# A change to a kernel

A Trainium2 kernel in raw Bass. Each change is traced through the code before it is run; then its result is given, and at the end why.

## The inputs

From the reference program:

~~~python
D_MODEL = 1024
BATCH = 1
SEQ = 512
DEPTH = 1
MIX_WIDTH = D_MODEL
SB_WIDTH = D_MODEL // 2
SB_HEADS = 8
SB_HEAD_DIM = SB_WIDTH // SB_HEADS
POOL_WIDTH = MIX_WIDTH - SB_WIDTH
POOL_WINDOWS = (2, 4, 8, 16)
POOL_GROUPS = len(POOL_WINDOWS)
POOL_GROUP_DIM = POOL_WIDTH // POOL_GROUPS
IN_WIDTH = 3 * SB_WIDTH + POOL_WIDTH
D_FF = -(-8 * D_MODEL // (3 * 256)) * 256
Q_BLOCK = 128
N_MOD = 6
EPS = 1e-6
CHUNK = 64
SSD_EXPAND = 2
SSD_INNER = SSD_EXPAND * D_MODEL
SSD_HEAD_DIM = 64
SSD_HEADS = SSD_INNER // SSD_HEAD_DIM
SSD_GROUPS = 4
SSD_HPG = SSD_HEADS // SSD_GROUPS
SSD_STATE = 128
SSD_CONV = 4
SSD_XBC = SSD_INNER + 2 * SSD_GROUPS * SSD_STATE
SCONV_DIM = D_MODEL
SCONV_K = 3
FFN_HIDDEN = ((8 * D_MODEL + 767) // 768) * 256
IN_SIZES = (SSD_INNER, SSD_XBC, SSD_HEADS, SCONV_DIM, SCONV_DIM, SCONV_DIM, D_MODEL, D_MODEL)
IN_DIM = sum(IN_SIZES)
IN_SPLITS = tuple(int(v) for v in np.cumsum(IN_SIZES)[:-1])
_drawn_inputs = setup_inputs
def setup_inputs(seed=0):
    out = dict(first_inputs(seed))
    for name, value in second_inputs(seed + 1).items():
        if name != "x":
            out[name + "_2"] = value
    return out
def setup_inputs(seed=0):
    import zlib
    import numpy as np
    out = dict(_drawn_inputs(seed))
    spreads = {}
    factors = {'b_cond': 2.863, 'ssd_conv_b_2': 8.0, 'ssd_norm_w_2': 2.842, 'norm_ffn_w_2': 2.799}
    for name, (base, spread) in spreads.items():
        noise = np.random.default_rng([zlib.crc32(name.encode()), seed]).standard_normal(out[name].shape)
        drawn = base * np.exp(spread * noise) if base else spread * noise
        out[name] = __import__('jax').numpy.asarray(drawn.astype(out[name].dtype))
    for name, factor in factors.items():
        out[name] = (out[name] * factor).astype(out[name].dtype)
    return out
~~~

## The kernel

This version passes the check below. Parts that the changes do not touch are left out, as marked.

~~~python
from contextlib import ExitStack
import concourse.bass as bass
from concourse import mybir
F32 = mybir.dt.float32
F32R = mybir.dt.float32r
ALU = mybir.AluOpType
ACT = mybir.ActivationFunctionType
P = 128
T = 512
D = 1024
KT = D // P
FT = 2816 // P
NCH = T // P
EPS = 1e-6
RING = 4
R0 = 4
LEAD = 3
# ... lines 18 to 20 left out
NZ = 1280
PARTS = [(T, NZ - T, [(1, 512), (3, 896), (2, 1024)]), (0, T, [(0, 0)])]
GROUPS = 4
BY_POOL = (1, 3)
HALF = (slice(0, T // 2), slice(T // 2, T))
# ... lines 26 to 34 stand in the diff
U_GU2, U_DN2, U_END = 212, 256, 288
STEPS = 2 * KT
BESIDE = {0: ("sc", 2), 1: ("sc", 3), 2: ("sc", 4), 3: ("bc", 1), 4: ("sc", 5), 5: ("sc", 6), 6: ("sc", 7), 7: ("bc", 2),
          8: ("pj", 0), 9: ("pj", 1), 10: ("pj", 2), 11: ("bc", 3), 12: ("pj", 3), 13: ("pj", 4), 14: ("pj", 5), 15: ("pj", 6)}
PARTS_OF = {"sc": ("c", "x", "b"), "bc": ("B", "C"), "pj": ("gb", "pj")}
def beside(kind, m):
# ... lines 41 to 75 left out
V, NV = {}, 0
for _n, _k in _VECS:
    V[_n] = NV
# ... lines 79 to 81 left out
C, NC = {}, 0
# ... lines 83 to 85 left out
def hybrid_blocks(nc, w8, w22, wcond, wdt, wpool, vecs, cons, atts, sels, xin, out):
    ctx = ExitStack()
    def sb(name, shape, dt=F32, stack=ctx):
        return stack.enter_context(nc.sbuf_tensor(name, shape, dt))
    def sem(name):
        return ctx.enter_context(nc.semaphore(name))
    with ctx:
        con = sb("con", [P, NC])
        abc_a = sb("abc_a", [P, 2, T])
        vec = sb("vec", [P, NV])
# ... lines 96 to 101 left out
        whi = sb("whi", [P, RING, 1024], F32R)
        wlo = sb("wlo", [P, RING, 1024], F32R)
        rr = sb("rr", [P, T])
        sq = sb("sq", [P, 2, T])
        ssum = sb("ssum", [P, T])
        cvec = sb("cvec", [P, KT])
        mod = sb("mod", [P, 48])
        amix = sb("amix", [P, KT])
# ... lines 110 to 112 left out
        halves = sb("halves", [P, 32])
        def region(build):
            with ExitStack() as s:
                return build(lambda name, shape, dt=F32, stack=s: sb(name, shape, dt, stack))
# ... lines 117 to 136 stand in the diff
            t.update(h2h=a("h2h", [P, KT, T], F32R), h2l=a("h2l", [P, KT, T], F32R), fh1=a("fh1", [P, FT, T], F32R),
                     fl1=a("fl1", [P, FT, T], F32R), hth=a("hth", [P, RING, T // 2]))
            with ExitStack() as s:
                t.update(sqx=a("sqx", [P, KT, T // 2], F32, s))
            t.update(sg1=a("sg1", [P, 2, T]), ff1=a("ff1", [P, 2, T]))
# ... lines 142 to 157 left out
        def phase_e(a):
# ... lines 159 to 184 left out
            t.update(eab=a("eab", [P, T]), yb=a("yb", [P, T]), gz=a("gz", [P, T]), abc_b=a("abc_b", [P, 2, T]))
            return t.values()
        (x_re, h3h, h3l, yh, vh, vl, cb, pr, cv, yl, yy, mh, ml, sga, ta, sgb, dt, dte, da, dta, ea, atok, toend, dec, cbm,
         btok, atg, xr, cx, th, xs, xdt, xde, seg, st, wdth, wdtl, eab, yb, gz, abc_b) = region(phase_e)
        PR = ctx.enter_context(nc.psum_tensor("PR", [P, 4, T], F32))
        AX = ctx.enter_context(nc.psum_tensor("AX", [P, 4, T], F32))
# ... lines 191 to 210 stand in the diff
        mix_ready, sg_ready, ff_ready, fh_ready, fl_ready = map(
            sem, ("mix_ready", "sg_ready", "ff_ready", "fh_ready", "fl_ready"))
        c_ready, pr_ready, cstep, cv_ready, vh_ready, vl_ready, sgb_ready, mrg_ready = map(
            sem, ("c_ready", "pr_ready", "cstep", "cv_ready", "vh_ready", "vl_ready", "sgb_ready", "mrg_ready"))
        xr_ready, tap, conv_ready, bc_ready, dt_done, dt_v, dt_a, acum_done, atok_ready = map(
            sem, ("xr_ready", "tap", "conv_ready", "bc_ready", "dt_done", "dt_v", "dt_a", "acum_done", "atok_ready"))
        cb_done, btr_done, rows_done, rows_ready, cbm_ready, btok_ready = map(
            sem, ("cb_done", "btr_done", "rows_done", "rows_ready", "cbm_ready", "btok_ready"))
        rows_kept = sem("rows_kept")
        abc_in = [sem(f"abc_in{j}") for j in range(2)]
        th_ready, xs_ready, xtr_done, xdt_ready, xde_ready, seg_ready, ex_ready, sc_ready = map(
            sem, ("th_ready", "xs_ready", "xtr_done", "xdt_ready", "xde_ready", "seg_ready", "ex_ready",
                  "sc_ready"))
        eab_ready, stp_done, st_step, y_done, yb_ready, yo_ready, y2_ready = map(
            sem, ("eab_ready", "stp_done", "st_step", "y_done", "yb_ready", "yo_ready", "y2_ready"))
        thz_ready, sz_ready, yv_ready, vsq_ready, yy_ready = map(
            sem, ("thz_ready", "sz_ready", "yv_ready", "vsq_ready", "yy_ready"))
        yh_ready, yl_ready, sga_ready, ta_ready, mh_ready, ml_ready = map(
            sem, ("yh_ready", "yl_ready", "sga_ready", "ta_ready", "mh_ready", "ml_ready"))
        block = ctx.enter_context(nc.Block())
        def con_(name, lo=0, n=P, rows=P):
            return con[0:rows, C[name] + lo:C[name] + lo + n]
# ... lines 233 to 240 left out
        def freed(name):
            kind, m = name
            if kind in ("B", "C", "xs"):
                return xr_ready, CONVS.index(name) + 1
            return {"c": c_ready, "x": pr_ready, "b": cv_ready, "gb": sgb_ready, "pj": mrg_ready, "z": sz_ready,
                    "ga": sga_ready, "A0": ta_ready}[kind], m + 1
# ... lines 247 to 252 stand in the diff
            if k in POOL_L:
                return hl_pool, len(BY_POOL) + len(POOL_L) * q + POOL_L.index(k) + 1
            return hl_ready, KT - len(BY_POOL) + (KT - len(POOL_L)) * q + k + 1 - sum(b < k for b in POOL_L)
        def r_half(q):
            return AX[:, (2, 0)[q % 2], HALF[q % 2]]
# ... lines 258 to 262 left out
        def spread(ap, shape):
            return ap.unsqueeze(len(ap.shape)).broadcast_to(shape)
        @block.sync
        def _(sp):
            def load_unit(u, j, src):
                if not isinstance(u, int) or u >= RING:
# ... lines 269 to 276 stand in the diff
                return w8[bass.ds(u, 1), :, :].rearrange("a p n -> (a p) n")
            def stream(first, end, at=0):
                with sp.Fori(0, (end - first) // RING) as i:
                    for j in range(RING):
                        load_unit(RING * i + (first + j), j, w8_at(RING * i + (first + j - at)))
            def down(first, block0):
                with sp.Fori(0, KT) as i:
# ... lines 284 to 307 stand in the diff
                load_cond(16 + j, j)
            for h in range(HEADS - 1):
                for u in (2 * h + 8, 2 * h + 9):
                    if u < U_OUT:
                        load_in(u)
# ... lines 313 to 319 left out
            sp.dma_start(wdtr[:, :, :], wdt[:, :, :]).then_inc(s_wdt, 16)
            down(U_DN1, 0)
            def load_rows(s):
                if s >= 2:
                    sp.wait_ge(seg_ready, 2 * s - 2)
                    sp.wait_ge(eab_ready, s - 1)
# ... lines 326 to 345 left out
            sp.wait_ge(s_keep, 16)
            sp.dma_start(x_re[:, :, :], x_keep[:, :, :]).then_inc(s_back, 16)
            stream(U_WO + RING, U_DN2, 32)
            down(U_DN2, KT)
            for k in range(KT):
                sp.wait_ge(out_ready, k + 1)
                sp.dma_start(out[:, k, :], outT[:, k, :]).then_inc(s_out, 16)
            sp.wait_ge(s_out, 16 * KT)
        @block.gpsimd
        def _(pool):
            def lo(i, c, parts=2):
                j, n = c % RING, 1024 // parts
                pool.wait_ge(hi_ready, RING * i + (c + 1))
                for a in range(0, 1024, n):
                    ins = pool.tensor_tensor(wlo[:, j, a:a + n], raw[:, j, a:a + n], whi[:, j, a:a + n], ALU.subtract)
                ins.then_inc(lo_ready, 1)
            def units(first, end):
# ... lines 363 to 380 stand in the diff
            h_lows(0, h2h, h2l)
            h_lows(1, h2h, h2l)
            units(U_GU1 + 4, U_SC)
            for u in range(U_SC, U_SC + 4):
                lo(0, u, parts=4)
# ... lines 386 to 391 left out
        def _(pe):
            def banks(taken, nb=4):
                n = len(taken)
                def wait(i, j):
                    it, pos = (i, j - nb) if j >= nb else (i - 1, j - nb + n)
                    s, base = taken[pos]
                    each = sum(r[0] is s for r in taken)
# ... lines 399 to 404 left out
            def unit(u, j, oh, ol, k0, n, bank, first=True, last=True, each=None, order=None):
                pe.wait_ge(hi_ready, u + 1)
                for i, k in enumerate(order or range(n)):
                    if each is not None:
                        pe.wait_ge(*each(k))
                    w = slice(k * P, (k + 1) * P)
                    pe.matmul(bank, whi[:, j, w], oh[:, k0 + k, :], start=first and i == 0, stop=False)
                    pe.matmul(bank, whi[:, j, w], ol[:, k0 + k, :], start=False, stop=False)
                pe.wait_ge(lo_ready, u + 1)
                for i, k in enumerate(order or range(n)):
                    mm = pe.matmul(bank, wlo[:, j, k * P:(k + 1) * P], oh[:, k0 + k, :], start=False,
                                   stop=last and i == n - 1)
                mm.then_inc(unit_used, 1)
# ... lines 418 to 422 left out
            def mix_sum(q, v):
                pe.wait_ge(vacc, v)
                pe.matmul(AX[:, 0, HALF[q % 2]], con_("ones"), ssum[:, HALF[q % 2]], start=True, stop=True).then_inc(ss_ready, 1)
# ... lines 426 to 430 left out
            def sumsq(first):
                for k in range(KT):
                    pe.wait_ge(sq_ready, first + k + 1)
                    mm = pe.matmul(AX[:, 0, :], con_("ones"), sq[:, k % 2, :], start=k == 0, stop=k == KT - 1)
                    mm.then_inc(sq_used, 1)
            def sum_once(n):
# ... lines 437 to 458 stand in the diff
                    pe.wait_ge(vtok_ready, p)
                if p >= 2:
                    pe.wait_ge(pooll_ready, p - 1)
                for c in range(NCH):
                    mm = pe.transpose(PR[:, 2, c * P:(c + 1) * P], vT[:, c * P:(c + 1) * P], con_("ident"))
# ... lines 464 to 470 stand in the diff
                for n, (_, _, blocks) in enumerate(PARTS):
# ... lines 472 to 482 stand in the diff
                    for part, ready in ((sph, sph_ready), (spl, spl_ready)):
                        pe.wait_ge(ready, 2 * h + n + 1)
                        for j, c in blocks:
                            mm = pe.matmul(AXf[:, c:c + T - j * P], late[:, 2, :], part[:, c:c + T - j * P],
                                           start=False, stop=part is spl and j == NCH - 1, skip_group_check=True)
# ... lines 488 to 491 left out
                    mm.then_inc(cum_done, 1)
            def values(h):
                p, e = h // 2, h % 2
                pe.wait_ge(w_ready, 2 * h + 2)
                pe.wait_ge(vtok_ready, p + 1)
                if e == 0 and p >= 1:
                    pe.wait_ge(mixl_ready, p)
                for j in range(NCH):
                    c = KCOL[j]
                    mm = pe.matmul(AX[64 * e:64 * e + 64, 3, j * P:T], vtok[:, p % 2, j, 64 * e:64 * e + 64],
                                   pw[:, c:c + T - j * P], start=j == 0, stop=j == NCH - 1, skip_group_check=True)
                mm.then_inc(pv_done, 1)
# ... lines 504 to 516 stand in the diff
                units = [QKVU.index(name) for name in BETWEEN[h]]
                in_unit(units[0])
                later_keys(h)
                for u in units[1:]:
                    in_unit(u)
# ... lines 522 to 534 left out
            for m in range(4):
# ... lines 536 to 541 left out
                unit(U_OUT + m, m, mixh, mixl, 0, KT, PR[:, m, :], order=OUT_K,
                     each=(lambda k: (mixl_ready, k + 1) if k < 4 else (pooll_ready, k - 3)) if m == 0 else None)
# ... lines 544 to 577 left out
            def gate_up(first, first_u, hh, hl, ready, gate_taken, up_taken):
                wait = banks([gate_taken, up_taken] * 2)
                with pe.Fori(first, FT // 2) as i:
                    for j in range(4):
                        wait(i, j)
                        unit(4 * i + (first_u + j), j, hh, hl, 0, KT, PR[:, j, :],
                             each=ready if j == 0 else None)
# ... lines 585 to 616 left out
            def mixed(name, oh=None, ol=None, k0=0, each=None):
                kind, m = name
# ... lines 619 to 653 left out
            def dt_running():
# ... lines 655 to 659 left out
                for c in range(NCH):
                    mm = pe.matmul(AX[0:32, 0, c * P:(c + 1) * P], da[:, c, :], con_("upto"), start=True, stop=True,
                                   skip_group_check=True)
# ... lines 663 to 754 left out
            with pe.Fori(0, 2) as i:
                for j in range(4):
                    wait(i, j)
                    unit(4 * i + (U_WO + j), j, mh, ml, 0, KT, PR[:, j, :],
                         each=(lambda k: (ml_ready, k + 1)) if j == 0 else None)
# ... lines 760 to 764 left out
        def _(act):
            def hi(i, per, c):
                j = c % RING
                if not isinstance(i, int) or per * i + c >= RING:
                    act.wait_ge(unit_used, per * i + (c - RING + 1))
                act.wait_ge(raw_in[j], (per // RING * 16) * i + 16 * (c // RING + 1))
                act.activation(whi[:, j, :], raw[:, j, :], ACT.Copy).then_inc(hi_ready, 1)
# ... lines 772 to 777 left out
            def rms(n, ready, count, width=D, bank=0, c=slice(0, T), dst=None):
                if dst is None:
                    act.preload_act_table_set("natural_log_exp_and_others")
                    dst = rr[:, :]
                act.wait_ge(ready, count)
                act.activation(dst, AX[:, bank, c], ACT.Ln, bias=vec_("eps", 0), scale=1.0 / width).then_inc(ln_ready, 1)
                act.wait_ge(ln_ready, n)
                act.activation(dst, dst, ACT.Exp, scale=-0.5).then_inc(r_ready, 1)
# ... lines 786 to 795 left out
            def split_half(q, hh, ks, shift=None):
                for k in ks:
                    act.wait_ge(ht_ready, KT + KT * q + k + 1)
                    h, dst = hth[:, k % RING, :], hh[:, k, HALF[q % 2]]
                    if shift is None:
# ... lines 801 to 841 stand in the diff
                    ins = act.activation(vT[:, :], PR[:, u % 2, :], ACT.Copy)
                else:
                    if p >= 1:
# ... lines 845 to 847 left out
                    ins = act.activation(padA[:, 16:], PR[:, u % 2, :], ACT.Copy)
                ins.then_inc(qkvu_ready, 1)
            def v_tok(p):
                act.wait_ge(vtr_done, p + 1)
                if p >= 2:
                    act.wait_ge(pv_done, 2 * p - 2)
                act.activation(vtok[:, p % 2, :, :].rearrange("p a b -> p (a b)"), PR[:, 2, :], ACT.Copy).then_inc(
                    vtok_ready, 1)
# ... lines 856 to 862 stand in the diff
                    act.wait_ge(az_ready, k)
                    act.activation(az[:, cols], az[:, cols], ACT.Exp, scale=-1.0).then_inc(e_ready, 1)
                    act.wait_ge(e_ready, k)
                    act.activation(az[:, cols], az[:, cols], ACT.Ln, bias=1.0).then_inc(l_ready, 1)
                for n, (c, w, _) in enumerate(PARTS):
                    act.wait_ge(sp_ready, 2 * h + n + 1)
                    if h >= 1:
                        act.wait_ge(cum_done, 2 * h)
                    act.activation(sph[:, c:c + w], sp_[:, c:c + w], ACT.Copy).then_inc(sph_ready, 1)
            def weights(h):
                for n, (c, w, _) in enumerate(PARTS):
                    act.wait_ge(cum_done, 2 * h + n + 1)
                    if h >= 1:
                        act.wait_ge(pv_done, h)
                    act.activation(pw[:, c:c + w], AXf[:, c:c + w], ACT.Exp).then_inc(w_ready, 1)
# ... lines 878 to 880 left out
            def pool_high(g):
                act.wait_ge(pooly_done, g + 1)
                act.activation(mixh[:, 4 + g, :], PR[:, 2, :], ACT.Copy, scale=vec_("pool_scale", g)).then_inc(
                    poolh_ready, 1)
# ... lines 885 to 890 stand in the diff
                soft(h)
                if h == 0:
                    v_tok(0)
# ... lines 894 to 1009 left out
            def silu(name):
                kind, g = name
# ... lines 1012 to 1014 left out
            def part(name):
                kind, m = name
# ... lines 1017 to 1068 left out
            for s in range(STEPS):
# ... lines 1070 to 1087 left out
                for e in range(2):
                    half = slice(64 * e, 64 * e + 64)
                    ins = act.activation(eab[half, :], abc(s)[half, e, :], ACT.Exp)
# ... lines 1091 to 1128 left out
            with act.Fori(0, 2) as i:
                for j in range(4):
# ... lines 1131 to 1133 left out
                    act.activation(tile(h4h, 4 * i + j), ht4[:, j, :], ACT.Copy).then_inc(hh_ready, 1)
# ... lines 1135 to 1147 left out
            rms(15, ss_ready, 10)
        @block.vector
        def _(dve):
# ... lines 1151 to 1172 stand in the diff
                def full(k):
                    if k >= RING:
                        dve.wait_ge(*h_low(q, k - RING))
                    elif q >= 1:
                        dve.wait_ge(*h_low(q - 1, k + RING))
                    dve.scalar_tensor_tensor(hth[:, k % RING, :], x[:, k, c], scale(k), r_half(q), ALU.mult,
                                             ALU.mult).then_inc(ht_ready, 1)
                full(0)
                for k in range(KT):
                    if k + 1 < KT:
                        full(k + 1)
                    if k not in POOL_L:
                        dve.wait_ge(hh_ready, KT + KT * q + k + 1)
                        if shift is None:
                            ins = dve.tensor_tensor(hl[:, k, c], hth[:, k % RING, :], hh[:, k, c], ALU.subtract)
                        else:
                            ins = dve.scalar_tensor_tensor(hl[:, k, c], hth[:, k % RING, :], shift(k), hh[:, k, c],
                                                           ALU.add, ALU.subtract)
                        ins.then_inc(hl_ready, 1)
                    beside(k)
            def half_x(q, mix, gate, beside=lambda k: None):
                c = HALF[q % 2]
                dve.wait_ge(r_ready, 2 * q + 2)
                def residual(k):
                    dve.wait_ge(upd_ready, KT * q + k + 1)
                    dve.tensor_tensor(x[:, k, c], x[:, k, c], step_half(q, k), ALU.add).then_inc(res_ready, 1)
# ... lines 1199 to 1202 left out
                                             ALU.mult).then_inc(upd_ready, 1)
                    if k > 0:
                        residual(k - 1)
                    beside(k)
# ... lines 1207 to 1220 stand in the diff
                dve.sem_inc(s, R0)
# ... lines 1222 to 1238 stand in the diff
                        dve.wait_ge(cum_done, 2 * h)
                    dve.scalar_tensor_tensor(sp_[:, c:c + w], AXf[:, c:c + w], 0.0, az[:, c:c + w], ALU.max,
                                             ALU.add).then_inc(sp_ready, 1)
                for n, (c, w, _) in enumerate(PARTS):
                    dve.wait_ge(sph_ready, 2 * h + n + 1)
                    dve.tensor_tensor(spl[:, c:c + w], sp_[:, c:c + w], sph[:, c:c + w], ALU.subtract).then_inc(
                        spl_ready, 1)
            def pool_step(ins):
                counts["pool"] += 1
                ins.then_inc(pstep, 1)
            def pooling(g):
                dve.wait_ge(qkvu_ready, nth("u", g) + 1)
                src = padA
                for s in range(g + 1):
                    dst, w = (padB, padC)[s % 2], 1 << s
                    pool_step(dve.tensor_tensor(dst[:, 16:], src[:, 16:], src[:, 16 - w:16 - w + T], ALU.add))
                    dve.wait_ge(pstep, counts["pool"])
                    src = dst
# ... lines 1257 to 1262 left out
                dve.tensor_tensor(pooled[:, 0:16], pfix[:, :], padA[:, 16:32], ALU.subtract).then_inc(pooled_ready, 1)
            def pool_low(g):
                dve.wait_ge(poolh_ready, g + 1)
                dve.scalar_tensor_tensor(mixl[:, 4 + g, :], PR[:, 2, :], vec_("pool_scale", g), mixh[:, 4 + g, :],
                                         ALU.mult, ALU.subtract).then_inc(pooll_ready, 1)
# ... lines 1268 to 1273 stand in the diff
                    pool_low((h - 3) // 2)
                if h in (2, 4, 6):
                    pair_low(h // 2 - 1)
                if h == 7:
                    pool_low(2)
# ... lines 1279 to 1285 stand in the diff
            pool_low(3)
            dve.wait_ge(msum_done, 6)
            dve.tensor_tensor(mod[:, 16:48], PR[:, 3, 16:48], cols("b_cond", 16, 32), ALU.add).then_inc(mod_ready, 1)
            def accumulate(i, per, c, slot, first, v0):
                dve.wait_ge(msq_ready, per * i + (first + c + 1))
                dve.wait_ge(vacc, per * i + (v0 + c))
                dve.tensor_tensor(ssum[:, :], ssum[:, :], sq[:, slot, :], ALU.add).then_inc(vacc, 1)
            def add_piece(pieces, n, first, v0):
# ... lines 1294 to 1296 left out
                dve.tensor_tensor(ssum[:, c], ssum[:, c], sq[:, n % 2, 0:c.stop - c.start], ALU.add).then_inc(vacc, 1)
# ... lines 1298 to 1361 left out
            def conv4(name):
                kind, m = name
# ... lines 1364 to 1374 left out
            def part(name):
                kind, m = name
# ... lines 1377 to 1451 left out
            for s in range(STEPS):
# ... lines 1453 to 1478 left out
                for e in range(2):
                    for c in range(NCH):
                        ins = dve.tensor_scalar(seg[:, e, c, :], abc(s)[:, e, c * P:(c + 1) * P],
# ... lines 1482 to 1550 left out
def kernel(**inputs):
# ... lines 1552 to 1562 left out
    s_b, s_c, s_x, g_a, g_b = (tiles(w2[:, s:s + 1024]) for s in range(5152, 10272, 1024))
# ... lines 1564 to 1578 left out
    wpool = np.ascontiguousarray(a["w_pool"][0].transpose(1, 0, 2))
    def column(v):
        return np.asarray(v).reshape(-1, P).T
    cols = [column(a["c"]), column(a["b_cond"]), column(a["g_mix_pre"]), column(a["g_mix_post"]), column(a["g_ffn_pre"]),
# ... lines 1583 to 1587 left out
    vecs = np.ascontiguousarray(np.concatenate(cols, axis=1))
# ... lines 1589 to 1591 left out
    atts = np.stack([i == j, np.where(i >= j, -2.0 ** 100, 0.0), -1.0 * (i >= j), -np.ones((P, P))], axis=1).astype(np.float32)
# ... lines 1593 to 1596 left out
    cons = np.concatenate([np.ones((P, P)), i > j, i <= j, i == j, inv], axis=1).astype(np.float32)
# ... lines 1598 to 1607 left out
~~~

## The check

Each version is built for the chip and then run in the instruction-level simulator with its race detector on. The run must end, and the outputs must be finite and agree with the reference within bounds. A version can fail by a data race, a semaphore race, a deadlock, NaN or inf, wrong values, a read of memory that it has not written, or a refusal by the build. The simulator fills memory that was never written with NaN and refuses most reads of bytes that still belong to an earlier tile.

## Change 1, to the kernel above

~~~diff
--- before.py
+++ after.py
@@ -26,9 +26,13 @@
 POOL_L = (5, 7)
 DOWN_K = [(0, 6), (6, 6), (12, 5), (17, 5)]
 QKVU = ["q0", "k0", "v0", "q1", "k1", "v1", "u0", "q2", "k2", "v2", "u1", "q3", "k3", "v3", "u2", "u3"]
+FIRST_COND = (8, 0, 9, 1, 2, 3, 4, 5, 6, 7, 10, 11, 12, 13, 14, 15)
+DIRECT = (8, 9)
 BETWEEN = [("q1", "k1"), ("v1", "u0"), ("q2", "k2"), ("v2", "u1"), ("q3", "k3"), ("v3",), ("u2",), ("u3",)]
 def nth(kind, p):
     return QKVU.index(f"{kind}{p}")
+def lows(u):
+    return sum(name[0] in "qk" for name in QKVU[:u + 1])
 OUT_K = (0, 1, 2, 4, 5, 6, 7, 3)
 U_IN, U_OUT, U_GU1, U_DN1 = 0, 16, 24, 68
 U_SC, U_WO = 100, 204
@@ -117,20 +121,24 @@
         def phase_a(a):
             with ExitStack() as s:
                 t = dict(mix1=a("mix1", [P, KT, T], F32, s))
-            t.update(h1h=a("h1h", [P, KT, T], F32R), h1l=a("h1l", [P, KT, T], F32R), mixh=a("mixh", [P, KT, T], F32R),
+            t.update(h1h=a("h1h", [P, KT, T], F32R), h1l=a("h1l", [P, KT, T], F32R))
+            with ExitStack() as s:
+                t.update(xn=a("xn", [P, KT, T], F32, s))
+            t.update(mixh=a("mixh", [P, KT, T], F32R),
                      mixl=a("mixl", [P, KT, T], F32R), cond=a("cond", [P, RING, 1024]), macc=a("macc", [P, 2, 1024]),
                      att=a("att", [P, 4, P]), late=a("late", [P, 4, P], F32R))
             with ExitStack() as s:
                 t.update(az=a("az", [P, NZ], F32, s), sp_=a("sp", [P, NZ], F32, s))
             t.update(sph=a("sph", [P, NZ], F32R), spl=a("spl", [P, NZ], F32R))
-            t.update(qT=a("qT", [P, 2, T]), kT=a("kT", [P, 2, T]), vT=a("vT", [P, T]), vtok=a("vtok", [P, 2, NCH, P]),
+            t.update(qh=a("qh", [P, 2, T], F32R), kh=a("kh", [P, 2, T], F32R), vT=a("vT", [P, T]), vtok=a("vtok", [P, 2, NCH, P]),
                      pw=a("pw", [P, NZ]),
                      padA=a("padA", [P, 16 + T]), padB=a("padB", [P, 16 + T]), padC=a("padC", [P, 16 + T]),
-                     pooled=a("pooled", [P, T]), wp=a("wp", [P, 4, P]), ht1=a("ht1", [P, RING, T]),
+                     pooled=a("pooled", [P, T]), wp=a("wp", [P, 4, P]))
+            t.update(ql=a("ql", [P, 2, T], F32R), kl=a("kl", [P, 2, T], F32R),
                      pfix=a("pfix", [P, 16]))
             return t.values()
-        (mix1, h1h, h1l, mixh, mixl, cond, macc, att, late, az, sp_, sph, spl, qT, kT, vT, vtok, pw, padA, padB, padC, pooled, wp,
-         ht1, pfix) = region(phase_a)
+        (mix1, h1h, h1l, xn, mixh, mixl, cond, macc, att, late, az, sp_, sph, spl, qh, kh, vT, vtok, pw, padA, padB, padC, pooled, wp,
+         ql, kl, pfix) = region(phase_a)
         def phase_f(a):
             with ExitStack() as s:
                 t = dict(mix2=a("mix2", [P, KT, T], F32, s))
@@ -191,20 +199,23 @@
         AXf = AX[:, :, :].rearrange("p a b -> p (a b)")
         raw_in = [sem(f"raw_in{j}") for j in range(RING)]
         cond_in = [sem(f"cond_in{j}") for j in range(RING)]
-        s_con, s_x, s_wdt, s_out, out_ready = map(sem, ("s_con", "s_x", "s_wdt", "s_out", "out_ready"))
+        s_vec, s_con, s_att, s_wp, s_sel, s_x, s_wdt, s_out, out_ready = map(
+            sem, ("s_vec", "s_con", "s_att", "s_wp", "s_sel", "s_x", "s_wdt", "s_out", "out_ready"))
         s_keep, s_back, wd_zero, dtt_ready, dtr_done = map(sem, ("s_keep", "s_back", "wd_zero", "dtt_ready", "dtr_done"))
         hi_ready, lo_ready, unit_used, cond_used = map(sem, ("hi_ready", "lo_ready", "unit_used", "cond_used"))
-        cvec_ready, mod_ready, msum_done = map(sem, ("cvec_ready", "mod_ready", "msum_done"))
+        cvec_ready, mod_ready, msum_done, full_ready, direct_used = map(
+            sem, ("cvec_ready", "mod_ready", "msum_done", "full_ready", "direct_used"))
         sq_ready, sq_used, ss_ready, ln_ready, r_ready = map(sem, ("sq_ready", "sq_used", "ss_ready", "ln_ready", "r_ready"))
         msq_ready, vacc = map(sem, ("msq_ready", "vacc"))
         half_done, sqx_ready, sqx_done = map(sem, ("half_done", "sqx_ready", "sqx_done"))
         ht_ready, hs_ready, hh_ready, hl_ready, hl_pool, upd_ready, res_ready = map(
             sem, ("ht_ready", "hs_ready", "hh_ready", "hl_ready", "hl_pool", "upd_ready", "res_ready"))
         qkvu_ready, vtr_done, vtok_ready = map(sem, ("qkvu_ready", "vtr_done", "vtok_ready"))
+        qkl_ready = sem("qkl_ready")
         late_ready, z_done, az_ready, e_ready, l_ready, sp_ready, sph_ready, spl_ready = map(
             sem, ("late_ready", "z_done", "az_ready", "e_ready", "l_ready", "sp_ready", "sph_ready", "spl_ready"))
-        cum_done, w_ready, pv_done, mixh_ready, mixl_ready = map(
-            sem, ("cum_done", "w_ready", "pv_done", "mixh_ready", "mixl_ready"))
+        mask_done, cum_done, w_ready, pv_done, mixh_ready, mixl_ready = map(
+            sem, ("mask_done", "cum_done", "w_ready", "pv_done", "mixh_ready", "mixl_ready"))
         pad_zero, pstep, pooled_ready, pooly_done, poolh_ready, pooll_ready = map(
             sem, ("pad_zero", "pstep", "pooled_ready", "pooly_done", "poolh_ready", "pooll_ready"))
         gs_ready, us_ready = map(sem, ("gs_ready", "us_ready"))
@@ -247,6 +258,13 @@
         def bank(name):
             kind, m = name
             return PR[:, SUMS.index(("A0", m) if kind == "A1" else name) % 4, :]
+        def cond_at(n):
+            at = FIRST_COND.index(n) if n < 2 * KT else n
+            return at % RING, at // RING + 1
+        def cond_taken(n):
+            if n in DIRECT:
+                return direct_used, DIRECT.index(n) + 1
+            return cond_used, n + 1 - sum(d < n for d in DIRECT)
         def lo_part(n, k):
             return shared(hl_ready, hl_pool, n, k)
         def h_low(q, k):
@@ -269,8 +287,12 @@
                     sp.wait_ge(lo_ready, u - (RING - 1))
                 sp.dma_start(raw[:, j, 0:src.shape[-1]], src).then_inc(raw_in[j], 16)
             def load_cond(n, j):
-                if not isinstance(n, int) or n >= RING:
-                    sp.wait_ge(cond_used, n - (RING - 1))
+                if n >= 2 * KT + RING:
+                    sp.wait_ge(*cond_taken(n - RING))
+                elif n >= 2 * KT:
+                    sp.wait_ge(*cond_taken(FIRST_COND[n - RING]))
+                elif FIRST_COND.index(n) >= RING:
+                    sp.wait_ge(*cond_taken(FIRST_COND[FIRST_COND.index(n) - RING]))
                 sp.dma_start(cond[:, j, :], wcond[bass.ds(n, 1), :, :].rearrange("a p n -> (a p) n")).then_inc(
                     cond_in[j], 16)
             def w8_at(u):
@@ -284,24 +306,20 @@
                     for j, (k0, n) in enumerate(DOWN_K):
                         load_unit(RING * i + (first + j), j,
                                   w22[bass.ds(i + block0, 1), :, k0 * P:(k0 + n) * P].rearrange("a p n -> (a p) n"))
-            sp.dma_start(vec[:, :], vecs[:, :]).then_inc(s_con, 16)
+            sp.dma_start(vec[:, :], vecs[:, :]).then_inc(s_vec, 16)
+            sp.dma_start(con[:, :], cons[:, :]).then_inc(s_con, 16)
+            for at in range(RING):
+                load_cond(FIRST_COND[at], at)
             sp.dma_start(x[:, :, :], xin[:, :, :]).then_inc(s_x, 16)
-            sp.dma_start(con[:, :], cons[:, :]).then_inc(s_con, 16)
-            sp.dma_start(att[:, :, :], atts[:, :, :]).then_inc(s_con, 16)
-            for n in range(RING):
-                load_cond(n, n)
-            with sp.Fori(0, 2) as i:
-                for j in range(RING):
-                    load_cond(RING * i + (RING + j), j)
+            for at in range(RING, 2 * KT):
+                load_cond(FIRST_COND[at], at % RING)
             def load_in(u):
                 kind, p = QKVU[u]
                 load_unit(u, u % RING, w8_at(4 * int(p) + "qkvu".index(kind)))
-            load_in(0)
-            for n in range(12, 16):
-                load_cond(n, n % RING)
-            for u in range(1, RING):
+            for u in range(RING):
                 load_in(u)
-            sp.dma_start(wp[:, :, :], wpool[:, :, :]).then_inc(s_con, 16)
+            sp.dma_start(att[:, :, :], atts[:, :, :]).then_inc(s_att, 16)
+            sp.dma_start(wp[:, :, :], wpool[:, :, :]).then_inc(s_wp, 16)
             for u in range(RING, 2 * RING):
                 load_in(u)
             for j in range(RING):
@@ -363,18 +381,19 @@
                 with pool.Fori(0, (end - first) // RING) as i:
                     for j in range(RING):
                         lo(i, first + j)
-            def lo_parts(n, ht, hh, hl):
-                for k in BY_POOL:
-                    pool.wait_ge(hh_ready, KT * n + k + 1)
-                    pool.tensor_tensor(hl[:, k, :], ht[:, k % RING, :], hh[:, k, :], ALU.subtract).then_inc(hl_pool, 1)
+            def lo_part_first(k):
+                pool.wait_ge(full_ready, k + 1)
+                pool.tensor_tensor(h1l[:, k, :], xn[:, k, :], h1h[:, k, :], ALU.subtract).then_inc(hl_pool, 1)
             def h_lows(q, hh, hl):
                 c = HALF[q % 2]
                 for k in POOL_L:
                     pool.wait_ge(hh_ready, KT + KT * q + k + 1)
                     pool.tensor_tensor(hl[:, k, c], hth[:, k % RING, :], hh[:, k, c], ALU.subtract).then_inc(hl_pool, 1)
-            for u in range(LEAD):
-                lo(0, u)
-            lo_parts(0, ht1, h1h, h1l)
+            lo(0, 0, parts=4)
+            for k in BY_POOL:
+                lo_part_first(k)
+            lo(0, 1, parts=4)
+            lo(0, 2, parts=4)
             units(LEAD, U_GU1 - 1)
             for u in range(U_GU1 - 1, U_GU1 + 4):
                 lo(0, u, parts=4)
@@ -437,22 +456,51 @@
                 pe.wait_ge(vacc, n)
                 pe.matmul(AX[:, 0, :], con_("ones"), ssum[:, :], start=True, stop=True).then_inc(ss_ready, 1)
             def mod_sum(m):
-                pe.wait_ge(cond_used, KT * (m + 1))
+                pe.wait_ge(*cond_taken(KT * m + KT - 1))
                 if m == 2:
                     pe.wait_ge(mod_ready, 1)
                 for k in range(KT):
                     mm = pe.matmul(PR[:, 3, KT * m + k:KT * m + k + 1], macc[:, m % 2, k * P:(k + 1) * P],
                                    con_("ones", 0, 1), start=True, stop=True)
                 mm.then_inc(msum_done, 1)
-            pe.wait_ge(s_con, 48)
+            def mod_first(m):
+                pe.wait_ge(*cond_taken(KT * m + KT - 1))
+                for k in range(KT):
+                    mm = pe.matmul(PR[:, 3, KT * m + k:KT * m + k + 1], macc[:, m, k * P:(k + 1) * P], con_("ones", 0, 1),
+                                   start=False, stop=True, skip_group_check=True)
+                mm.then_inc(msum_done, 1)
+            def mod_direct(n):
+                j, uses = cond_at(n)
+                pe.wait_ge(cond_in[j], 16 * uses)
+                for k in range(KT):
+                    mm = pe.matmul(PR[:, 3, KT + k:KT + k + 1], cond[:, j, k * P:(k + 1) * P], cvec[:, n - KT:n - KT + 1],
+                                   start=False, stop=True, skip_group_check=True)
+                mm.then_inc(direct_used, 1)
+            def first_unit():
+                pe.wait_ge(hi_ready, 1)
+                for k in range(KT):
+                    pe.wait_ge(hh_ready, k + 1)
+                    pe.matmul(PR[:, 0, :], whi[:, 0, k * P:(k + 1) * P], h1h[:, k, :], start=k == 0, stop=False)
+                pe.wait_ge(lo_ready, 1)
+                for k in range(KT):
+                    pe.matmul(PR[:, 0, :], wlo[:, 0, k * P:(k + 1) * P], h1h[:, k, :], start=False, stop=False)
+                for k in range(KT):
+                    pe.wait_ge(*lo_part(0, k))
+                    mm = pe.matmul(PR[:, 0, :], whi[:, 0, k * P:(k + 1) * P], h1l[:, k, :], start=False, stop=k == KT - 1)
+                mm.then_inc(unit_used, 1)
+            pe.wait_ge(s_vec, 16)
+            pe.wait_ge(s_con, 16)
+            pe.matmul(PR[:, 3, 0:16], con_("ident"), vec[:, V["b_cond"]:V["b_cond"] + 16], start=True, stop=True)
+            pe.wait_ge(cvec_ready, 1)
+            mod_direct(8)
+            mod_direct(9)
             sumsq(0)
-            mod_sum(0)
-            mod_sum(1)
+            mod_first(0)
+            mod_first(1)
             def in_unit(u):
                 if u >= 2:
                     pe.wait_ge(qkvu_ready, u - 1)
-                unit(u, u % RING, h1h, h1l, 0, KT, PR[:, u % 2, :],
-                     each=(lambda k: lo_part(0, k)) if u == 0 else None)
+                unit(u, u % RING, h1h, h1l, 0, KT, PR[:, u % 2, :])
             def v_turn(p):
                 pe.wait_ge(qkvu_ready, nth("v", p) + 1)
                 if p >= 1:
@@ -464,7 +512,7 @@
                 mm.then_inc(vtr_done, 1)
             def scores(h):
                 p, r = h // 2, slice(64 * (h % 2), 64 * (h % 2) + 64)
-                pe.wait_ge(qkvu_ready, nth("k", p) + 1)
+                pe.wait_ge(qkl_ready, lows(nth("k", p)))
                 if h == 0:
                     pe.wait_ge(mod_ready, 1)
                     pe.wait_ge(late_ready, 1)
@@ -472,11 +520,9 @@
                     if h >= 1:
                         pe.wait_ge(w_ready, 2 * h - 1 + n)
                     for j, c in blocks:
-                        pe.matmul(AXf[:, c:c + T - j * P], kT[r, p % 2, j * P:(j + 1) * P], qT[r, p % 2, j * P:T],
-                                  start=j != 3, stop=False, skip_group_check=True)
-                    for j, c in blocks:
-                        mm = pe.matmul(AXf[:, c:c + P], late[:, 0, :], late[:, 1, :], start=False, stop=False,
-                                       skip_group_check=True)
+                        for i, (ks, qs) in enumerate(((kh, qh), (kh, ql), (kl, qh))):
+                            mm = pe.matmul(AXf[:, c:c + T - j * P], ks[r, p % 2, j * P:(j + 1) * P], qs[r, p % 2, j * P:T],
+                                           start=j != 3 and i == 0, stop=False, skip_group_check=True)
                     mm.then_inc(z_done, 1)
             def later_keys(h):
                 for n, (_, _, blocks) in enumerate(PARTS):
@@ -504,13 +550,14 @@
             def pool_map(g):
                 pe.wait_ge(pooled_ready, g + 1)
                 if g == 0:
-                    pe.wait_ge(s_con, 64)
+                    pe.wait_ge(s_wp, 16)
                 pe.wait_ge(vtok_ready, min(g + 2, 4))
                 if g >= 2:
                     pe.wait_ge(pooll_ready, g)
                 pe.matmul(PR[:, 2, :], wp[:, g, :], pooled[:, :], start=True, stop=True).then_inc(pooly_done, 1)
-            for u in range(3):
-                in_unit(u)
+            first_unit()
+            in_unit(1)
+            in_unit(2)
             scores(0)
             v_turn(0)
             for h in range(HEADS):
@@ -801,41 +848,37 @@
                         ins = act.activation(dst, h, ACT.Copy)
                     elif k in POOL_L:
                         act.activation(h, h, ACT.Identity, bias=shift(k)).then_inc(hs_ready, 1)
-                        act.wait_ge(hs_ready, len(BY_POOL) + len(POOL_L) * q + POOL_L.index(k) + 1)
+                        act.wait_ge(hs_ready, len(POOL_L) * q + POOL_L.index(k) + 1)
                         ins = act.activation(dst, h, ACT.Copy)
                     else:
                         ins = act.activation(dst, h, ACT.Identity, bias=shift(k))
                     ins.then_inc(hh_ready, 1)
-            def split_h(ht, hh, shift):
-                for k in range(KT):
-                    act.wait_ge(ht_ready, k + 1)
-                    if k in BY_POOL:
-                        act.activation(ht[:, k % RING, :], ht[:, k % RING, :], ACT.Identity, bias=shift(k)).then_inc(
-                            hs_ready, 1)
-                        act.wait_ge(hs_ready, BY_POOL.index(k) + 1)
-                        ins = act.activation(hh[:, k, :], ht[:, k % RING, :], ACT.Copy)
-                    else:
-                        ins = act.activation(hh[:, k, :], ht[:, k % RING, :], ACT.Identity, bias=shift(k))
-                    ins.then_inc(hh_ready, 1)
+            def full(k):
+                act.wait_ge(hh_ready, k + 1)
+                act.activation(xn[:, k, :], xn[:, k, :], ACT.Identity, bias=mod[:, k:k + 1], scale=amix[:, k:k + 1]).then_inc(
+                    full_ready, 1)
             for s in (mix_ready, sg_ready):
                 act.sem_inc(s, R0)
-            act.wait_ge(s_con, 48)
+            act.wait_ge(s_vec, 16)
             act.activation(cvec[:, :], vec[:, V["c"]:V["c"] + KT], ACT.Silu).then_inc(cvec_ready, 1)
             squares()
-            act.activation(late[:, :, :], att[:, :, :], ACT.Copy).then_inc(late_ready, 1)
-            rms(1, sq_used, 8)
-            for u in range(LEAD):
-                hi(0, 4, u)
-            split_h(ht1, h1h, lambda k: mod[:, k:k + 1])
+            rms(1, sq_used, 8, dst=AX[:, 1, :])
+            hi(0, 4, 0)
+            for k in range(4):
+                full(k)
+            hi(0, 4, 1)
+            for k in range(4, KT):
+                full(k)
+            hi(0, 4, 2)
             def in_result(u):
                 p, kind = int(QKVU[u][1]), "qkvu".index(QKVU[u][0])
                 act.wait_ge(unit_used, u + 1)
                 if kind == 0:
                     if p >= 2:
                         act.wait_ge(z_done, 4 * p - 4)
-                    ins = act.activation(qT[:, p % 2, :], PR[:, u % 2, :], ACT.Copy, scale=0.125)
+                    ins = act.activation(qh[:, p % 2, :], PR[:, u % 2, :], ACT.Copy, scale=0.125)
                 elif kind == 1:
-                    ins = act.activation(kT[:, p % 2, :], PR[:, u % 2, :], ACT.Copy)
+                    ins = act.activation(kh[:, p % 2, :], PR[:, u % 2, :], ACT.Copy)
                 elif kind == 2:
                     if p >= 1:
                         act.wait_ge(vtr_done, p)
@@ -856,7 +899,7 @@
             def soft(h):
                 for n, (c, w, _) in enumerate(PARTS):
                     k, cols = 2 * h + n + 1, slice(c, c + w)
-                    act.wait_ge(z_done, k)
+                    act.wait_ge(mask_done, k)
                     if h >= 1:
                         act.wait_ge(sp_ready, k - 2)
                     act.activation(az[:, cols], AXf[:, cols], ACT.Abs).then_inc(az_ready, 1)
@@ -885,6 +928,8 @@
             def pair_high(p):
                 act.wait_ge(pv_done, 2 * p + 2)
                 act.activation(mixh[:, p, :], AX[:, 3, :], ACT.Copy).then_inc(mixh_ready, 1)
+            act.wait_ge(s_att, 16)
+            act.activation(late[:, :, :], att[:, :, :], ACT.Copy).then_inc(late_ready, 1)
             for u in range(3):
                 in_step(u)
             for h in range(HEADS):
@@ -1151,22 +1196,18 @@
             counts = {"pool": 0}
             def cols(name, k=0, n=KT):
                 return vec[:, V[name] + k:V[name] + k + n]
-            def make_h(scale, shift, ht, hh, hl):
-                dve.wait_ge(r_ready, 1)
-                def full(k):
-                    if k >= RING:
-                        dve.wait_ge(*lo_part(0, k - RING))
-                    dve.scalar_tensor_tensor(ht[:, k % RING, :], x[:, k, :], scale(k), rr[:, :], ALU.mult,
-                                             ALU.mult).then_inc(ht_ready, 1)
-                full(0)
+            def norm_x(k):
+                dve.tensor_tensor(xn[:, k, :], x[:, k, :], AX[:, 1, :], ALU.mult).then_inc(ht_ready, 1)
+            def make_h():
                 for k in range(KT):
-                    if k + 1 < KT:
-                        full(k + 1)
+                    dve.wait_ge(ht_ready, k + 1)
+                    dve.tensor_scalar(h1h[:, k, :], xn[:, k, :], amix[:, k:k + 1], mod[:, k:k + 1], ALU.mult,
+                                      ALU.add).then_inc(hh_ready, 1)
+                for k in range(KT):
                     if k in BY_POOL:
                         continue
-                    dve.wait_ge(hh_ready, k + 1)
-                    dve.scalar_tensor_tensor(hl[:, k, :], ht[:, k % RING, :], shift(k), hh[:, k, :], ALU.add,
-                                             ALU.subtract).then_inc(hl_ready, 1)
+                    dve.wait_ge(full_ready, k + 1)
+                    dve.tensor_tensor(h1l[:, k, :], xn[:, k, :], h1h[:, k, :], ALU.subtract).then_inc(hl_ready, 1)
             def half_h(q, scale, shift, hh, hl, beside=lambda k: None):
                 c = HALF[q % 2]
                 dve.wait_ge(r_ready, 2 * q + 3)
@@ -1207,14 +1248,15 @@
                 residual(KT - 1)
             def mod_unit(n):
                 m, k = n // KT, n % KT
-                dve.wait_ge(cond_in[n % RING], 16 * (n // RING + 1))
-                if k == 0:
+                j, uses = cond_at(n)
+                dve.wait_ge(cond_in[j], 16 * uses)
+                if k == 0 or n == 10:
                     if m >= 2:
                         dve.wait_ge(msum_done, m - 1)
-                    ins = dve.tensor_scalar(macc[:, m % 2, :], cond[:, n % RING, :], cvec[:, k:k + 1], None, ALU.mult)
+                    ins = dve.tensor_scalar(macc[:, m % 2, :], cond[:, j, :], cvec[:, k:k + 1], None, ALU.mult)
                 else:
-                    dve.wait_ge(cond_used, n)
-                    ins = dve.scalar_tensor_tensor(macc[:, m % 2, :], cond[:, n % RING, :], cvec[:, k:k + 1],
+                    dve.wait_ge(*cond_taken(n - 1))
+                    ins = dve.scalar_tensor_tensor(macc[:, m % 2, :], cond[:, j, :], cvec[:, k:k + 1],
                                                    macc[:, m % 2, :], ALU.mult, ALU.add)
                 ins.then_inc(cond_used, 1)
             for s in (gs_ready, us_ready, ff_ready):
@@ -1222,17 +1264,33 @@
             for m in (padA, padB, padC):
                 dve.memset(m[:, 0:16], 0.0).then_inc(pad_zero, 1)
             dve.wait_ge(cvec_ready, 1)
-            for n in range(16):
+            for n in list(range(8)) + [10, 11, 12]:
                 mod_unit(n)
+            dve.wait_ge(s_x, 16)
+            dve.wait_ge(r_ready, 1)
+            for n in (13, 14, 15):
+                norm_x(2 * (n - 13))
+                norm_x(2 * (n - 13) + 1)
+                mod_unit(n)
+            norm_x(6)
+            norm_x(7)
             dve.wait_ge(msum_done, 2)
-            dve.tensor_tensor(mod[:, 0:16], PR[:, 3, 0:16], cols("b_cond", 0, 16), ALU.add).then_inc(mod_ready, 1)
-            dve.wait_ge(mod_ready, 1)
-            dve.scalar_tensor_tensor(amix[:, :], mod[:, 8:16], 1.0, cols("g_mix_pre"), ALU.add, ALU.mult).then_inc(
+            dve.tensor_scalar(mod[:, 0:8], PR[:, 3, 0:8], 1.0, None, ALU.mult).then_inc(mod_ready, 1)
+            dve.scalar_tensor_tensor(amix[:, :], PR[:, 3, 8:16], 1.0, cols("g_mix_pre"), ALU.add, ALU.mult).then_inc(
                 mod_ready, 1)
             dve.wait_ge(mod_ready, 2)
-            dve.wait_ge(s_x, 16)
-            make_h(lambda k: amix[:, k:k + 1], lambda k: mod[:, k:k + 1], ht1, h1h, h1l)
+            make_h()
+            def mask(h):
+                for n, (_, _, blocks) in enumerate(PARTS):
+                    dve.wait_ge(z_done, 2 * h + n + 1)
+                    if h == 0 and n == 0:
+                        dve.wait_ge(s_att, 16)
+                    for c, w in ((512, 1), (896, 2)) if n == 0 else ((0, 1),):
+                        z = AXf[:, c:c + w * P].rearrange("p (a b) -> p a b", a=w)
+                        ins = dve.tensor_tensor(z, z, att[:, 1, :].unsqueeze(1).broadcast_to([P, w, P]), ALU.add)
+                    ins.then_inc(mask_done, 1)
             def soft_plus(h):
+                mask(h)
                 for n, (c, w, _) in enumerate(PARTS):
                     dve.wait_ge(l_ready, 2 * h + n + 1)
                     if h >= 1:
@@ -1268,6 +1326,16 @@
             def pair_low(p):
                 dve.wait_ge(mixh_ready, p + 1)
                 dve.tensor_tensor(mixl[:, p, :], AX[:, 3, :], mixh[:, p, :], ALU.subtract).then_inc(mixl_ready, 1)
+            def qk_low(kind, p):
+                u = nth(kind, p)
+                dve.wait_ge(qkvu_ready, u + 1)
+                if p >= 2 and kind == "q":
+                    dve.wait_ge(z_done, 4 * p - 4)
+                dst, src = (ql, qh) if kind == "q" else (kl, kh)
+                dve.scalar_tensor_tensor(dst[:, p % 2, :], PR[:, u % 2, :], 0.125 if kind == "q" else 1.0, src[:, p % 2, :],
+                                         ALU.mult, ALU.subtract).then_inc(qkl_ready, 1)
+            qk_low("q", 0)
+            qk_low("k", 0)
             for h in range(HEADS):
                 soft_plus(h)
                 if h in (3, 5):
@@ -1279,7 +1347,11 @@
                 if h in (2, 4):
                     pooling(h // 2 - 1)
                 for n in range(16 + 4 * h, 20 + 4 * h):
+                    if n == 18 + 4 * h and h in (0, 2, 4):
+                        qk_low("q", h // 2 + 1)
                     mod_unit(n)
+                if h in (0, 2, 4):
+                    qk_low("k", h // 2 + 1)
                 if h in (6, 7):
                     pooling(h - 4)
             pair_low(3)
~~~

### Trace

1. The hunks, in order.
- Constants: `FIRST_COND`, `DIRECT`, `lows`.
- `phase_a`: adds `xn` under `mixh`; `qT`/`kT` become `qh`/`kh`; `ql`/`kl` replace `ht1`.
- Semaphores: `s_con` is split; `full_ready`, `direct_used`, `qkl_ready`, `mask_done` are new.
- `cond_at`, `cond_taken` and `load_cond`: new load order over the four `cond` slots.
- Sync: loads reordered.
- Pool: `lo_part_first` reads `xn`, `h1h`.
- PE: bias and direct matmuls into `PR` bank 3; `first_unit`; scores from three products; the diagonal matmul is removed.
- ACT: `full(k)` on `xn`; Ln/Exp into `AX` bank 1; `qh`/`kh` results; `soft` waits on `mask_done`.
- DVE: `norm_x`, `make_h`, `mask`, `qk_low`, the new order of `mod_unit`.

2. Space. `ht1` was RING*T*4 = 8192 bytes per partition; `ql` plus `kl` are 2*2*512*4 = 8192. `qh`/`kh` equal `qT`/`kT`. `xn` and `mixh` are both 16384 bytes, so `xn` lies under `mixh`. Growth is nil.

3. Do the `cond` counts hold? Positions 0..3 hold units 8, 0, 9, 1. Position 4 (unit 2, slot 0) waits on `cond_taken(8)`, which is `direct_used` 1. Position 5 (unit 3, slot 1) waits on `cond_taken(0)`, which is `cond_used` 1. Position 6 (unit 4) waits on `direct_used` 2. DVE runs 0..7, 10..15. Unit 10 gives `cond_used` 9, and `cond_taken(10)` is 11 - 2 = 9. Unit 15 gives 14 = 16 - 2. Unit 16, slot 0, waits for `FIRST_COND[12]` = unit 12, position 12, slot 0, and expects load 16//4+1 = 5 in that slot. `n == 10` starts `macc[:, 1]` afresh in place of 8. The counts agree.

4. Does the bank 3 accumulation hold? The bias matmul with `start=True` writes columns 0:16 and sets their bits. `mod_direct` and `mod_first` then use `start=False` and add. Each `mod_first` column gets one product; columns 8..15 also get two direct ones. The b_cond bias is therefore included once, and the DVE reads no longer add it. `mod[:, 0:8]` and `amix` keep their meaning. `mod_sum(2)` waits only for `mod_ready` 1 while `amix` still reads bank 3; it also waits for `cond_taken(23)`, from DVE instructions after `make_h`, which follows `dve.wait_ge(mod_ready, 2)`. That closes it.

5. `AX` bank 1: `rms(..., dst=AX[:, 1, :])` writes fp32, legal for ScalarE, and `norm_x` has one PSUM input. `sumsq` uses bank 0, so bank 1 is not shared with it. The first PE write to bank 1 is `scores(0)`, after `qkl_ready` 2, which DVE raises after `norm_x`. In `norm_x`/`make_h`, `xn[k]` goes through `ht_ready`, `hh_ready`, `full_ready` in turn; `h1l` is formed on Pool for k = 1, 3 and on DVE otherwise. `first_unit` waits on `lo_part(0, k)` before each `h1l` read. Closed.

6. `mask`: part 0 diagonals are at 512 (j=1), 896 (j=3), 1024 (j=2); `((512, 1), (896, 2))` covers them. Part 1 covers 0. `att[:, 1]` is the -2^100 triangle previously added by the late matmul. `mask` waits on `z_done`, `soft` on `mask_done`, so PE, DVE and ACT take turns on those banks. One PSUM input per instruction. Legal.

7. `qk_low` is a new second reader of the unit banks:
`dve.wait_ge(qkvu_ready, u + 1)` and then a read of `PR[:, u % 2, :]`.
Formerly only ACT's `in_result` evacuated these, and `qkvu_ready` marked the bank free. Does anything tell PE that DVE has also finished?

8. First trip: q0 is unit 0, bank 0; k0 is unit 1, bank 1; v0 is unit 2, bank 0. ACT copies q0 into `qh` and raises `qkvu_ready` to 1. DVE's `qk_low("q", 0)` waits for exactly 1 and then reads bank 0. PE runs `first_unit()`, `in_unit(1)`, `in_unit(2)`. `in_unit(2)` has `pe.wait_ge(qkvu_ready, u - 1)`, again 1, then overwrites `PR[:, 0, :]` with a `start=True` matmul. Both are released by the same increment.

9. Could another wait in `in_unit(2)` carry the order? `unit` waits on `hi_ready` 3, raised by ACT's `hi(0, 4, 2)` before any result is copied, and on `lo_ready` 3, raised by Pool after `hi_ready`; that second wait also comes after the first writes. `each` is now None. `unit_used` is raised by PE itself. None of these follows `qkl_ready`. The only printed wait on `qkl_ready` is in `scores`, `pe.wait_ge(qkl_ready, lows(nth("k", p)))`, and `scores(0)` is issued after `in_unit(2)`. An omitted line of `in_step` could only delay ACT, and `qkvu_ready` 1 must be out before DVE itself can start the read. The read of bank 0 and the overwrite are unordered.

10. Does the length of `in_unit(1)` protect it? Its 24 matmuls make the DVE read likely to finish first in time, but that is no synchronisation. The Trainium skill's PSUM page says a TensorE write and a VectorE read in the same bank and quadrant collide with no arbitration, and that PSUM is to be guarded by semaphores.

11. Later trips: unit 3 (q1, bank 1, after k0) follows `scores(0)`, whose wait for `qkl_ready` 2 covers it. Unit 5 (v1, bank 1) reuses q1's bank under `qkvu_ready` 4, and `qk_low("q", 1)` reads there after the same count 4; code between is partly left out, so that pair is left open. `qh` reuse at p = 2 waits on `z_done` 4, and `scores` had waited for `qkl_ready`, so the SBUF slots are safe.

12. Deadlock check: DVE's `qk_low("q", 1)` sits after `soft_plus(0)` and needs unit 3, which PE issues first in `BETWEEN[0]` without waiting on a later DVE step in the printed lines. No cycle shows.

13. Weighing: steps 2 to 6 close, and no illegal operand or unwritten read appears. The fault of steps 8 and 9 is certain as an ordering gap on every schedule, early in the kernel. Values would probably survive the simulator's timing, but the race detector should report PE's write of `PR` bank 0 for v0 against DVE's read for `ql`. The forecast is a data race on PSUM.

Verdict before the run: it fails with a data race (chance of passing: 6 in 100).

### Result

The version failed with a data race.

~~~text
PsumBankConflict: PSUM bank conflict (core 0): PE WRITE(PR) and the earlier DVE READ(PR) both use PSUM bank 0, partitions 0-31, and nothing orders them: the earlier instruction is DVE instruction #42 and engine PE is only synchronized with DVE instructions through #41.
Prior Instruction I-8913 : DVE TensorScalarPtr wait:S[qkvu_ready]>=1 out=[dt.float32r@ql_set:[[1024, 128], [1, 512]]] in=[dt.float32@PR_set:[[2048, 128], [1, 512]], 0.125, dt.float32r@qh_set:[[1024, 128], [1, 512]]] op0=AluOpType.mult reverse0=False op1=AluOpType.subtract reverse1=False apply_transpose=False is_tensor_scalar_addr=False is_scalar_tensor_tensor=True is_tensor_tensor_scan=False negate_second_output=False  update:S[qkl_ready]++1
Current Instruction I-968 :  PE Matmult wait:S[hi_ready]>=3 out=[dt.float32@PR_set:[[2048, 128], [1, 512]]] in=[dt.float32r@h1h_set:[[4096, 128], [1, 512]], dt.float32r@whi_set+2048:[[4096, 128], [1, 128]]] start_tensor_calc=True stop_tensor_calc=False tile_size=(128, 128) tile_position=(0, 0) 
  Fi
~~~

## Trying a fix

Steps 8 and 9 found this: I-8913 is `qk_low("q", 0)`, DVE #42; I-968 opens `in_unit(2)` on bank 0, with PE synchronized only through #41. A unit must await the low part of unit `u - 2` when that is q or k, including units 5 to 14.

~~~diff
--- before.py
+++ after.py
@@ -501,4 +501,6 @@
                 if u >= 2:
                     pe.wait_ge(qkvu_ready, u - 1)
+                    if QKVU[u - 2][0] in "qk":
+                        pe.wait_ge(qkl_ready, lows(u - 2))
                 unit(u, u % RING, h1h, h1l, 0, KT, PR[:, u % 2, :])
             def v_turn(p):
~~~

`in_unit(2)` now waits for `qkl_ready` 1, raised by the bank 0 read, and units 3, 5, 6, 9, 10, 13 and 14 get the counts 2 to 8. Each count in the head loop comes from the previous DVE iteration, before the `soft_plus(h)` that `later_keys(h)` needs anyway, so no printed cycle appears. The risks are a left-out wait on PE that closes one, and a second fault hidden behind the first. Chance of passing: 85 in 100.

The patched version passed the check.

The pass confirms that the wait orders v0's overwrite of bank 0 after the read for `ql`; the patched version was not run on a chip. It cures the fault: each added wait holds a unit until DVE has finished its read of the bank that the unit overwrites. Unit 3's wait repeats that of `scores(0)`. "Each count in the head loop comes from the previous DVE iteration" is false for unit 3, whose count precedes the loop, and unit 14, whose count comes at `h` = 4, two before.

## Why change 1 failed

The deciding rule is that two engines on one PSUM bank and quadrant need an order between them; it comes from the checker's message and the Trainium skill's PSUM page. Before the change the printed code has only ACT reading q and k results, so `qkvu_ready` did mean that the bank was free. A chip has the same gap: an overlap raises an error and spoils data. Whether these two overlap in time was not run.

The trace in hindsight. The forecast was right, and steps 7 to 9 decided it. Step 9's remark on `in_step` and step 11 rest on left-out lines. Step 11 left the pair of unit 5 and `qk_low("q", 1)` open; the failing run does not settle it, because the check stopped at unit 2, but the patch guards it too, with `lows(3)` = 3. The message bears out step 10: the 24 matmuls of `in_unit(1)` between do not count as an order. The pass of the patched version supports steps 2 to 6 and 12, whose changes it keeps.

To carry over. When a change adds a second engine reading a PSUM bank, check that the next writer of that bank is ordered after that reader's access, by the reader's own semaphore or by another wait that can only pass after it. A later unit may be covered by a wait placed before it, as unit 3 is by the wait in `scores(0)`. The signal that also started the reader is not enough.
